# A change to a kernel

A Trainium2 kernel in raw Bass for eight cores. Each change is traced through the code before it is run; then its result is given, and at the end why.

## The inputs

From the reference program:

~~~python
D_MODEL = 1024
BATCH = 16
SEQ = 2048
DEPTH = 1
RET_HEADS = 4
RET_DK = 128
RET_DV = 256
RET_CHUNK = 128
NSA_HEADS = 8
NSA_KV_GROUPS = 2
NSA_GROUP_HEADS = NSA_HEADS // NSA_KV_GROUPS
NSA_DK = 64
CMP_BLOCK = 32
CMP_STRIDE = 16
CMP_HIDDEN = 256
SEL_BLOCK = 64
SEL_TOPK = 8
WINDOW = 512
D_FF = 2816
CONV_W = 3
EPS = 1e-6
NEG = -1e30
FORCE = 1e9
IN_SIZES = (RET_HEADS * RET_DK, RET_HEADS * RET_DK, RET_HEADS * RET_DV, RET_HEADS * RET_DV,
            NSA_HEADS * NSA_DK,
            NSA_KV_GROUPS * NSA_DK, NSA_KV_GROUPS * NSA_DK, NSA_KV_GROUPS * NSA_DK,
            NSA_KV_GROUPS * NSA_DK, NSA_KV_GROUPS * NSA_DK, NSA_KV_GROUPS * NSA_DK,
            3 * NSA_HEADS, D_MODEL, D_MODEL)
N_IN = sum(IN_SIZES)
def setup_inputs(seed: int = 0) -> dict:
    key = jax.random.key(seed)
    ks = jax.random.split(key, 24)
    f32 = jnp.float32
    def nrm(k, shape, fan_in):
        return jax.random.normal(k, shape, f32) * (fan_in ** -0.5)
    def gain(k, shape):
        return 1.0 + 0.01 * jax.random.normal(k, shape, f32)
    L = DEPTH
    return {
        "x": jax.random.normal(ks[0], (BATCH, SEQ, D_MODEL), f32),
        "norm_mix": gain(ks[1], (L, D_MODEL)),
        "w_in": nrm(ks[2], (L, D_MODEL, N_IN), D_MODEL),
        "ret_gn_g": gain(ks[3], (L, RET_HEADS * RET_DV)),
        "cmp_pos_k": 0.02 * jax.random.normal(ks[4], (L, CMP_BLOCK, NSA_DK), f32),
        "cmp_w1_k": nrm(ks[5], (L, CMP_BLOCK * NSA_DK, CMP_HIDDEN), CMP_BLOCK * NSA_DK),
        "cmp_b1_k": 0.01 * jax.random.normal(ks[6], (L, CMP_HIDDEN), f32),
        "cmp_w2_k": nrm(ks[7], (L, CMP_HIDDEN, NSA_DK), CMP_HIDDEN),
        "cmp_pos_v": 0.02 * jax.random.normal(ks[8], (L, CMP_BLOCK, NSA_DK), f32),
        "cmp_w1_v": nrm(ks[9], (L, CMP_BLOCK * NSA_DK, CMP_HIDDEN), CMP_BLOCK * NSA_DK),
        "cmp_b1_v": 0.01 * jax.random.normal(ks[10], (L, CMP_HIDDEN), f32),
        "cmp_w2_v": nrm(ks[11], (L, CMP_HIDDEN, NSA_DK), CMP_HIDDEN),
        "w_ret_o": nrm(ks[12], (L, RET_HEADS * RET_DV, D_MODEL), RET_HEADS * RET_DV),
        "w_nsa_o": nrm(ks[13], (L, NSA_HEADS * NSA_DK, D_MODEL), NSA_HEADS * NSA_DK),
        "w_out": nrm(ks[14], (L, D_MODEL, D_MODEL), D_MODEL),
        "norm_ffn": gain(ks[15], (L, D_MODEL)),
        "w_up": nrm(ks[16], (L, D_MODEL, 2 * D_FF), D_MODEL),
        "conv_w": nrm(ks[17], (L, CONV_W, D_FF), CONV_W),
        "conv_b": 0.01 * jax.random.normal(ks[18], (L, D_FF), f32),
        "w_down": nrm(ks[19], (L, D_FF, D_MODEL), D_FF),
        "norm_final": gain(ks[20], (D_MODEL,)),
    }
~~~

## The kernel

This version passes the check below. Parts that the changes do not touch are left out, as marked.

~~~python
import contextlib
import numpy as np
import ml_dtypes
import concourse.bass as bass
import concourse.mybir as mybir
from concourse.bass_utils import run_bass_kernel_spmd
F32 = mybir.dt.float32
BF16 = mybir.dt.bfloat16
ALU = mybir.AluOpType
AF = mybir.ActivationFunctionType
AXX = mybir.AxisListType.X
S_LEN = 2048
D = 1024
DFF = 2816
NFC = DFF // 128
# ... lines 16 to 19 left out
TT = 256
NSEQ = 2
NTOK = NSEQ * S_LEN
NTL = NTOK // TT
TPS = S_LEN // TT
class Lane:
    def __init__(self, eng, own=None):
# ... lines 27 to 30 left out
    def wait_ge(self, sem, value):
        if value > self.seen.get(sem.name, 0):
            self.seen[sem.name] = value
            self.e.wait_ge(sem, value)
    def settle(self, ins):
        self.n += 1
        ins.then_inc(self.own, 1)
        self.e.wait_ge(self.own, self.n)
def ordinals(order, *kinds):
    out = {}
    for lab in order:
        if lab[0] in kinds:
            out[lab] = len(out) + 1
    return out
def running(order, kinds, of):
    out = [0]
    for lab in order:
        if lab[0] in kinds:
# ... lines 49 to 66 left out
    qaug = np.zeros((2, 4, 4, S_LEN))
# ... lines 68 to 98 left out
class Prog:
# ... lines 100 to 103 left out
    def din(self, name, shape, dt=F32):
        self.in_names.append(name)
        return self.nc.dram_tensor(name, list(shape), dt, kind="ExternalInput").ap()
    def sb(self, name, shape, dt):
        self.uid += 1
        return self.st.enter_context(self.nc.sbuf_tensor(f"s{self.uid}_{name}", list(shape), dt))
    def sem(self, name):
        return self.sst.enter_context(self.nc.semaphore(name))
    def build(self):
# ... lines 113 to 127 left out
        self.w1 = [self.din("w1k", [2048, 256]), self.din("w1v", [2048, 256])]
        self.w2 = [self.din("w2k", [256, 64]), self.din("w2v", [256, 64])]
# ... lines 130 to 136 left out
        self.x1_scr = nc.dram_tensor("x1_scr", [NTOK, D], F32, kind="Internal").ap()
        self.ma_scr = nc.dram_tensor("ma_scr", [128, 8 * NTOK], BF16, kind="Internal").ap()
        self.mav = self.ma_scr.rearrange("p (c n) -> p c n", c=8)
        self.hT_scr = nc.dram_tensor("hT_scr", [128, 8, NTOK], BF16, kind="Internal").ap()
        self.wup_scr = nc.dram_tensor("wup_scr", [NFC, 128, 2048], BF16, kind="Internal").ap()
# ... lines 142 to 146 left out
        self.wgb_scr = nc.dram_tensor("wgb_scr", [128, 8192], BF16, kind="Internal").ap()
        self.wout_scr = nc.dram_tensor("wout_scr", [128, 8192], BF16, kind="Internal").ap()
        self.vs_scr = nc.dram_tensor("vs_scr", [128, NTOK // 128, 130], BF16, kind="Internal").ap()
        self.vw_scr = nc.dram_tensor("vw_scr", [128, NTOK // 128, 130], BF16, kind="Internal").ap()
        with contextlib.ExitStack() as st, contextlib.ExitStack() as sst:
            self.st, self.sst = st, sst
            self.banks = [st.enter_context(nc.psum_tensor(f"psf{i}", [128, 512], F32)) for i in range(7)]
# ... lines 154 to 156 left out
            self.SG = self.sb("SG", [128, NTOK // 128, 24], F32)
# ... lines 158 to 165 left out
            self.CR = [self.AR[:, 16384 + k * 4096:20480 + k * 4096].rearrange("p (g n) -> p g n", g=2) for k in range(2)]
# ... lines 167 to 173 stand in the diff
                self.pass_a()
# ... lines 175 to 190 left out
        self.xt = [self.sb(f"xt{i}", [128, D], F32) for i in range(4)]
# ... lines 192 to 197 left out
            lane.wait_ge(self.s_load[j], 16 * ((upto - j + 7) // 8))
    def load_cr(self, eng, s, k):
# ... lines 200 to 208 stand in the diff
        for p in pairs:
            w = self.w1s[k][:, p, nch * 128:(nch + 1) * 128]
            q = 2 * (p % 8)
            if p < 8:
                ins = eng.matmul(dst, lhsT=w, rhs=cr[:, :, :, q, :], start=(p == 0), stop=False, skip_group_check=True)
            else:
                eng.matmul(dst[:, :, :, 0:15], lhsT=w, rhs=cr[:, :, :, q, 1:16], start=False, stop=(p == 15), skip_group_check=True)
                ins = eng.matmul(dst[:, :, 0:TPS - 1, 15], lhsT=w, rhs=cr[:, :, 1:TPS, q, 0], start=False, stop=(p == 15), skip_group_check=True)
        return ins
    def pass_a(self):
        nc = self.nc
        ident, psb, banks = self.ident, self.psb, self.banks
        xt, xn, ss, junk, mhalf = self.xt, self.xn, self.ss, self.junk, self.mhalf
        lg = np.log1p(-np.exp2(-5.0 - np.arange(4, dtype=np.float64)))
        decay = [float(np.exp(lg[h] * 128)) for h in range(4)]
        gen = banks[0:3]
# ... lines 225 to 234 left out
        hTs = [self.sb(f"hTA{b}", [128, 8, TT], BF16) for b in range(2)]
# ... lines 236 to 246 left out
        maT = self.sb("maT", [128, 8, TT], BF16)
# ... lines 248 to 250 left out
        on = self.sb("on4", [128, D], F32)
        stt = self.sb("stt", [128, 4, 6], F32)
        mv = self.sb("mv", [128, 4, 4], F32)
        SG = self.SG
        w2 = self.w2s
# ... lines 256 to 258 left out
        hidT = [self.sb(f"hidT{k}", [128, 2, 2, 127], BF16) for k in range(2)]
# ... lines 260 to 265 left out
        order = [("sq", k // 2, k % 2) for k in range(4)]
        halves = [project(t) for t in range(2)]
# ... lines 268 to 273 left out
        for t in range(NTL):
# ... lines 275 to 291 left out
            for i, lab in enumerate(core):
                order.append(lab)
                upto = ((i + 1) * len(fill) + len(core) - 1) // len(core)
                order += fill[n:upto]
# ... lines 296 to 303 stand in the diff
        gen_dve = running(order, GEN, {"q": 1, "g": 1, "ya": 1, "pos": 1})
        ti = ordinals(order, "tr", "rot", "zt")
# ... lines 306 to 310 left out
        s_x = [self.sem(f"r_x{i}") for i in range(4)]
        s_sq, s_rs, s_xn = self.sem("r_sq"), self.sem("r_rs"), self.sem("r_xn")
        s_tr, s_ta, s_td = self.sem("r_tr"), self.sem("r_ta"), self.sem("r_td")
        s_gen, s_ga, s_gd = self.sem("r_gen"), self.sem("r_ga"), self.sem("r_gd")
# ... lines 315 to 320 left out
        s_st, s_h, s_kv = self.sem("r_st"), [self.sem(f"r_h{i}") for i in range(2)], [self.sem(f"r_kv{i}") for i in range(2)]
        def pe_body(eng):
            pe = Lane(eng)
            def gen_bank(lab):
                i = gi[lab]
                if i > 3:
                    pe.wait_ge(s_ga, gen_act[i - 3])
                    pe.wait_ge(s_gd, gen_dve[i - 3])
                return gen[(i - 1) % 3]
# ... lines 330 to 335 left out
            for lab in order:
# ... lines 337 to 406 left out
                elif kind == "pos":
                    k, nch = lab[2], lab[3]
                    bank = gen_bank(lab)
                    pe.wait_ge(self.s_w1, 32)
                    pe.wait_ge(s_pb, 2)
                    for p in range(16):
# ... lines 413 to 427 stand in the diff
                                ins = eng.matmul(bank[g * 64:(g + 1) * 64, 0:127], lhsT=w2[0][:, nch, :], rhs=hidT[0][:, nch, g, :], start=(nch == 0), stop=(nch == 1), skip_group_check=True)
# ... lines 429 to 470 left out
        def act_body(eng):
            act = Lane(eng, s_act)
            for lab in order:
# ... lines 474 to 519 left out
                elif kind == "val":
                    sub = lab[2]
                    act.wait_ge(s_one, 1)
                    act.wait_ge(s_kv[b], 48 * (t // 2))
# ... lines 524 to 540 stand in the diff
                    act.wait_ge(s_R, ki[lab])
                    act.wait_ge(s_po, n + 1)
                    eng.copy(out=Rb[:].rearrange("p h e -> p (h e)"), in_=R[:].rearrange("p h e -> p (h e)")).then_inc(s_Rb, 1)
# ... lines 544 to 703 left out
        def sp_body(eng):
# ... lines 705 to 720 left out
            for lab in order:
# ... lines 722 to 724 left out
                if lab == ("inner", NTL - 1, 0):
                    sp.wait_ge(s_gen, gi[("g", NTL - 1, 1, 1)])
                    self.landed(sp, self.n_load)
                    for b2 in range(2):
                        sp.wait_ge(s_kv[b2], 48 * 4)
                    for k in range(2):
                        eng.dma_start(out=self.w1s[k].rearrange("p q n -> p (q n)"), in_=self.w1_scr[k]).then_inc(self.s_w1, 16)
# ... lines 732 to 737 stand in the diff
                    eng.dma_start(out=xt[k % 4][:], in_=self.x[k * 128:(k + 1) * 128, :]).then_inc(s_x[k % 4], 16)
                elif kind == "tr" and lab[2] == 1:
                    sp.wait_ge(s_ta, tr_act[ti[lab]])
# ... lines 741 to 753 left out
        with nc.Block() as block:
            block.tensor(pe_body)
            block.scalar(act_body)
# ... lines 757 to 764 stand in the diff
        LAT = 0.2
        order, fin, free = [], {}, {"SP": 0.0, "PE": 0.0, "ACT": 0.0, "DVE": 0.0, "POOL": 0.0}
        waiting = []
# ... lines 768 to 804 left out
        def run(main, begin, end):
# ... lines 806 to 808 left out
            while any(s for k in kinds for s in k):
# ... lines 810 to 828 left out
                w, s, _ = pick
                did[w] += s[0][1]
                take(s.pop(0))
        def pairs_of(n):
            pairs = self.pairs[n]
# ... lines 834 to 840 stand in the diff
                masked = j == i or (sel == 0 and i >= 4 and j == i - 4)
# ... lines 842 to 868 left out
        def group(name, pieces, us, follow, engine, ev, ev_us, more=()):
            out = []
            for i in range(pieces):
                lab = name + (i,)
                last = i == pieces - 1
                others = [(ev, engine, ev_us, [lab])] + list(more) if last else []
                out.append((lab, us, follow if i == 0 else [], (name, ev), others))
            return out
# ... lines 877 to 897 left out
        def epilogue(n):
# ... lines 899 to 905 left out
            for cc in range(0, 8, 2):
                e += group(("no", n, cc), 1, 0.87, [("otrev", n, 0), ("otrev", n, 1), ("gbev", n, cc)], "DVE", ("noev", n, cc), 0.69,
                           [(("merge", n, cc), "POOL", 1.17, [("noev", n, cc)])])
            for sub in range(2):
# ... lines 910 to 922 stand in the diff
        for n in range(NTL):
            waiting.append((("ldm", n), "SP", 0.0, [("wo", n - 1, 1, 1, 1)] if n >= 1 else []))
            for sub in range(2):
                waiting.append((("ldx", n, sub), "SP", 0.0, [("woev", n - 1, sub, 0), ("woev", n - 1, sub, 1)] if n >= 1 else []))
            if n >= 1 and n + 1 < NTL:
                waiting.append((("ldq", n + 1), "SP", 0.0, [("A",) + p for p in self.pairs[n - 1]]))
# ... lines 929 to 939 stand in the diff
        return order
    def pass_b(self):
        nc = self.nc
        ident, SG, KCM, VCO = self.ident, self.SG, self.KCM, self.VCO
        wnq, wno = self.wnq, self.wno
        scb, gen, acc = self.banks[0:3], self.banks[3:6], [self.banks[6], self.bank7]
# ... lines 946 to 948 left out
        AROW = (slice(96, 100), slice(32, 36))
        KST = [[self.KV0[:, g * S_LEN:(g + 1) * S_LEN] for g in range(2)], [self.sb(f"KST1{g}", [128, S_LEN], BF16) for g in range(2)]]
        KWT = [[self.KV0[:, (2 + g) * S_LEN:(3 + g) * S_LEN] for g in range(2)], [self.sb(f"KWT1{g}", [128, S_LEN], BF16) for g in range(2)]]
        VS1 = [self.sb(f"VS1{s}", [128, 16, 2, 65], BF16) for s in range(NSEQ)]
        VW1 = [self.sb(f"VW1{s}", [128, 16, 2, 65], BF16) for s in range(NSEQ)]
# ... lines 954 to 960 stand in the diff
        far = self.sb("far", [128, 128], BF16)
        impB = self.sb("impB", [128, 512], BF16)
        hTs = [self.sb(f"hTB_{b}", [128, 8, TT], BF16) for b in range(3)]
        QTs = [[self.sb(f"QT{b}{g}", [128, 4, TT], BF16) for g in range(2)] for b in range(2)]
        maT = self.sb("maTN", [128, 8, TT], BF16)
# ... lines 966 to 971 left out
        rdc = [self.sb(f"rdc{i}", [128, 16], F32) for i in range(2)]
# ... lines 973 to 978 left out
        qaug = self.cd["c_qaug"].rearrange("a (r t) -> a r t", r=4)
        self.pairs = []
# ... lines 981 to 987 stand in the diff
            self.pairs.append(out)
        order = self.b_order()
        pi = ordinals(order, "A")
        xi = ordinals(order, "X")
        vi = ordinals(order, "C")
# ... lines 993 to 999 stand in the diff
                if lab[-1] == 0:
                    gs[lab[:-1]] = len(gs) + 1
# ... lines 1002 to 1009 stand in the diff
        noi = ordinals(order, "noev")
# ... lines 1011 to 1014 left out
        last_pair = {n: max(pi[("A",) + p] for p in self.pairs[n]) for n in range(NTL)}
        s_act, s_dve = self.sem("a_act"), self.sem("a_dve")
        s_c, s_zero = self.sem("a_c"), self.sem("a_zero")
        s_h = [self.sem(f"a_h{i}") for i in range(3)]
        s_x = [self.sem(f"a_x{i}") for i in range(2)]
        s_m, s_wb = self.sem("a_m"), self.sem("a_wb")
        s_ks = [self.sem(f"a_ks{i}") for i in range(NSEQ)]
        s_qa = [self.sem(f"a_qa{i}") for i in range(2)]
        s_gen, s_ga, s_gd = self.sem("a_gen"), self.sem("a_ga"), self.sem("a_gd")
        s_cm, s_ct = self.sem("a_cm"), self.sem("a_ct")
        s_sc, s_exp, s_mask, s_pv = self.sem("a_sc"), self.sem("a_exp"), self.sem("a_mask"), self.sem("a_pv")
        s_fin, s_add, s_nso, s_mer = self.sem("a_fin"), self.sem("a_add"), self.sem("a_nso"), self.sem("a_mer")
        s_o = [self.sem(f"a_o{i}") for i in range(2)]
        def pe_body(eng):
            pe = Lane(eng)
            def gen_bank(g):
                i = gs[g]
                if i > 3:
                    was = g_list[i - 4]
                    ev = self.qev(*was[1:]) if was[0] == "q" else (reader[was[0]],) + was[1:]
                    if ev in ga:
                        pe.wait_ge(s_ga, ga[ev])
                    else:
# ... lines 1038 to 1044 stand in the diff
                        pe.wait_ge(s_ga, ga[ev])
                    else:
                        pe.wait_ge(s_gd, gd[ev])
            pe.wait_ge(s_zero, 1)
            for lab in order:
                kind, n = lab[0], lab[1]
                b = n % 2
                g_id = lab[:-1]
                if kind == "q":
# ... lines 1054 to 1060 stand in the diff
                    if dr == 1:
                        ins.then_inc(s_gen, 1)
                elif kind == "gb":
                    cc, dc = lab[2], lab[3]
                    bank = gen_bank(g_id)
                    pe.wait_ge(s_wb, 16)
                    for kc in range(8):
# ... lines 1068 to 1105 stand in the diff
                    pe.wait_ge(s_cm, cmi[("c_mask", n, sub)])
                    src = cpe[sub]
# ... lines 1108 to 1112 left out
                elif kind == "c_selT":
                    sub = lab[2]
                    bank = gen_bank(g_id)
                    pe.wait_ge(s_ct, cti[("c_top", n, sub)])
# ... lines 1117 to 1123 stand in the diff
                    pe.wait_ge(s_ks[s], 16 * 12)
                    pe.wait_ge(s_gd, gd[("c_sel", n, sub)])
                    pe.wait_ge(s_exp, p - 3)
                    eng.matmul(scb[(p - 1) % 3][:, :].rearrange("p (r t) -> p r t", r=4), lhsT=KT[0:KD[g], j * 128:(j + 1) * 128],
# ... lines 1128 to 1134 stand in the diff
                    V1 = (VS1 if sel else VW1)[s]
                    if j == j0:
# ... lines 1137 to 1169 left out
        def act_body(eng):
            act = Lane(eng, s_act)
            for lab in order:
# ... lines 1173 to 1179 stand in the diff
                        act.wait_ge(s_gen, ge[("c_pi", n - 1, sub)])
                        act.wait_ge(s_gen, ge[("c_po", n - 1, sub)])
                    eng.activation(out=cpe[sub][0:nb, g, :], in_=gen[(gs[src] - 1) % 3][0:nb, :], func=AF.Exp, scale=0.125).then_inc(s_ga, 1)
                elif kind == "qea":
                    rr = lab[2]
                    src = ("q", n, rr)
                    bank = gen[(gs[src] - 1) % 3]
                    act.wait_ge(s_gen, ge[src])
                    if n >= 2:
# ... lines 1189 to 1212 stand in the diff
                    act.wait_ge(s_gen, ge[src])
                    act.wait_ge(s_gd, gd[at_noi[m - 2]] if m > 2 else 0)
                    eng.activation(out=sgb[(m - 1) % 2][:], in_=gen[(gs[src] - 1) % 3][:, :], func=AF.Tanh, scale=0.5).then_inc(s_ga, 1)
# ... lines 1216 to 1220 left out
        def dve_body(eng):
# ... lines 1222 to 1232 left out
            for lab in order:
                kind, n = lab[0], lab[1]
                b = n % 2
                if kind == "qev":
# ... lines 1237 to 1240 left out
                    if n >= 2:
                        dve.wait_ge(s_sc, last_pair[n - 2])
                    for g in range(2):
                        ins = eng.tensor_copy(out=QTs[b][g][QROW[g], 2 * rr:2 * rr + 2, :], in_=bank[QROW[g], :].rearrange("p (a n) -> p a n", a=2))
# ... lines 1245 to 1251 stand in the diff
                    for g in range(2):
                        dve.wait_ge(s_ga, ga[("c_exp", n, sub, g)])
                    eng.tensor_tensor(out=pe3, in0=pe3, in1=cmask[0:nb, i * 128:(i + 1) * 128].unsqueeze(1).to_broadcast([nb, 8, 128]), op=ALU.mult).then_inc(s_cm, 1)
                elif kind == "c_imp":
# ... lines 1256 to 1264 left out
                    eng.tensor_tensor(out=it8[sub][:], in0=bank3[:, :, 1:33], in1=rdc[sub][:, 0:8].unsqueeze(2).to_broadcast([128, 8, 32]), op=ALU.mult).then_inc(s_gd, 1)
                elif kind == "c_o":
# ... lines 1267 to 1280 stand in the diff
                        dve.wait_ge(s_gen, ge[("c_selT", n - 1, sub)])
# ... lines 1282 to 1289 left out
                elif kind == "c_sel":
# ... lines 1291 to 1293 left out
                    for g in range(2):
                        ins = eng.tensor_copy(out=QTs[b][g][SROW[g], :, sub * 128:(sub + 1) * 128], in_=gen[(gs[src] - 1) % 3][SROW[g], 0:128].unsqueeze(1).to_broadcast([32, 4, 128]))
# ... lines 1296 to 1302 stand in the diff
                    pt3 = pt[:].rearrange("p (r t) -> p r t", r=4)
                    keep = caus if j == i else far
# ... lines 1305 to 1318 stand in the diff
                    sub = lab[2]
# ... lines 1320 to 1330 left out
                    eng.scalar_tensor_tensor(out=tmb[(m - 1) % 2][:], in0=sgb[(gbi[("gbev", n, cc)] - 1) % 2][:], scalar=1.0, in1=gen[(gs[src] - 1) % 3][:, :],
                                             op0=ALU.add, op1=ALU.mult).then_inc(s_gd, 1)
# ... lines 1333 to 1340 left out
        def pool_body(eng):
            pool = Lane(eng)
            for lab in order:
# ... lines 1344 to 1359 left out
                elif kind == "merge":
# ... lines 1361 to 1367 stand in the diff
            def load_keys(s, g, KT, d):
                src = self.k_scr.rearrange("p k n -> k p n")[d, g * 64:(g + 1) * 64, :]
                eng.dma_start(out=KT[s][g][QROW[g], :], in_=src[:, s * S_LEN:(s + 1) * S_LEN]).then_inc(s_ks[s], 16)
                eng.dma_start(out=KT[s][g][AROW[g], :], in_=self.cd["c_kaug"]).then_inc(s_ks[s], 16)
                if KT is KST:
# ... lines 1373 to 1437 stand in the diff
            block.tensor(pe_body)
# ... lines 1439 to 1442 left out
    def pass_f(self):
        nc = self.nc
        ident, psb, banks = self.ident, self.psb, self.banks
        xt, xn, ss, junk = self.xt, self.xn, self.ss, self.junk
        mhalf = self.mhalf
        wupB = self.sb("wupB", [128, 6, 2048], BF16)
        wups = self.wups + [wupB[:, i, :] for i in range(6)]
# ... lines 1450 to 1456 left out
        hTs = [self.sb(f"hTF{b}", [128, 8, TT], BF16) for b in range(2)]
# ... lines 1458 to 1462 left out
        order = [("sq", 0, 0), ("sq", 0, 1), ("xn", 0, 0), ("tr", 0, 0), ("xn", 0, 1), ("tr", 0, 1)]
# ... lines 1464 to 1489 left out
        for lab in order:
# ... lines 1491 to 1496 left out
        for lab in order:
# ... lines 1498 to 1510 left out
        s_x = [self.sem(f"f_x{i}") for i in range(4)]
# ... lines 1512 to 1514 left out
        s_o = [self.sem(f"f_o{i}") for i in range(2)]
# ... lines 1516 to 1639 left out
        def sp_body(eng):
            sp = Lane(eng)
            for k in range(2):
                eng.dma_start(out=xt[k][:], in_=self.x1_scr[k * 128:(k + 1) * 128, :]).then_inc(s_x[k], 16)
# ... lines 1644 to 1650 stand in the diff
                f1 = min(NFC, 4 * i + 4)
# ... lines 1652 to 1716 left out
~~~

## The check

Each version is built for the chip and then run in the instruction-level simulator with its race detector on. The run must end, and the outputs must be finite and agree with the reference within bounds. A version can fail by a data race, a semaphore race, a deadlock, NaN or inf, wrong values, a read of memory that it has not written, or a refusal by the build. The simulator fills memory that was never written with NaN and refuses most reads of bytes that still belong to an earlier tile.

## Change 1, to the kernel above

~~~diff
--- before.py
+++ after.py
@@ -167,7 +167,8 @@
             self.s_load = [self.sem(f"load{j}") for j in range(8)]
             self.s_wf = [self.sem(f"wf{j}") for j in range(22)]
             self.w_c, self.n_load = 36, 53
-            self.s_cr, self.s_kc, self.s_w1, self.s_wn = self.sem("cr"), self.sem("kc"), self.sem("w1"), self.sem("wn")
+            self.s_kc, self.s_w1, self.s_wn = self.sem("kc"), self.sem("w1"), self.sem("wn")
+            self.s_cr = [[self.sem(f"cr{s}{k}") for k in range(2)] for s in range(NSEQ)]
             with contextlib.ExitStack() as st2, nc.psum_tensor("psbA", [128, 1024], BF16) as self.psb:
                 self.st = st2
                 self.alloc_x(2)
@@ -200,9 +201,9 @@
         for g in range(2):
             src = self.k_scr.rearrange("p k n -> k p n")[k, g * 64:(g + 1) * 64, :]
             src = src[:, s * S_LEN:(s + 1) * S_LEN]
-            eng.dma_start(out=self.CR[k][0:64, g, :], in_=src).then_inc(self.s_cr, 16)
+            eng.dma_start(out=self.CR[k][0:64, g, :], in_=src).then_inc(self.s_cr[s][k], 16)
             eng.dma_start(out=self.CR[k][64:128, g, :].rearrange("p (t x) -> p t x", t=TPS)[:, :, 0:240],
-                          in_=src.rearrange("p (t x) -> p t x", t=TPS)[:, :, 16:256]).then_inc(self.s_cr, 16)
+                          in_=src.rearrange("p (t x) -> p t x", t=TPS)[:, :, 16:256]).then_inc(self.s_cr[s][k], 16)
     def hidden(self, eng, bank, k, nch, pairs):
         cr = self.CR[k].rearrange("p g (t q c) -> p g t q c", t=TPS, q=16)
         dst = bank[:, 0:256].rearrange("p (g t c) -> p g t c", g=2, t=TPS)
@@ -296,8 +297,10 @@
                 n = max(n, upto)
         t = NTL - 1
         order += [("pos", t, k, nch) for k in range(2) for nch in range(2)]
-        order += [("rot", t, 1)] + [("ya", t, cc) for cc in range(4)]
-        order += [("hid", t, k, nch) for k in range(2) for nch in range(2)] + [("cmp", t, 0), ("cmp", t, 1)]
+        for s in range(NSEQ):
+            order += [("hid", t, s, k, nch) for k in range(2) for nch in range(2)] + [("cmp", t, s, k) for k in range(2)]
+            if s == 0:
+                order += [("rot", t, 1)] + [("ya", t, cc) for cc in range(4)]
         GEN = ("q", "k", "v", "g", "ga", "key", "val", "ya", "pos", "hid", "cmp")
         gi = ordinals(order, *GEN)
         gen_act = running(order, GEN, {"q": 1, "k": 1, "v": 1, "g": 1, "ga": 1, "key": 1, "val": 1, "hid": 1, "cmp": 1})
@@ -413,15 +416,15 @@
                         ins = eng.matmul(bank[:, 0:2], lhsT=self.w1s[k][:, p, nch * 128:(nch + 1) * 128], rhs=posb[k][:, 2 * p:2 * p + 2], start=(p == 0), stop=(p == 15))
                     ins.then_inc(s_gen, 1)
                 elif kind == "hid":
-                    k, nch = lab[2], lab[3]
+                    s, k, nch = lab[2:]
                     bank = gen_bank(lab)
-                    pe.wait_ge(self.s_cr, 128)
+                    pe.wait_ge(self.s_cr[s][k], 64)
                     self.hidden(eng, bank, k, nch, range(16)).then_inc(s_gen, 1)
                 elif kind == "cmp":
-                    k = lab[2]
+                    s, k = lab[2:]
                     bank = gen_bank(lab)
                     self.landed(pe, self.w_c + 4)
-                    pe.wait_ge(s_ga, gen_act[gi[("hid", t, k, 1)]])
+                    pe.wait_ge(s_ga, gen_act[gi[("hid", t, s, k, 1)]])
                     for g in range(2):
                         for nch in range(2):
                             if k == 0:
@@ -524,17 +527,19 @@
                     eng.copy(out=vst[b][:, :, sub, :, 0:64], in_=bank[:, 0:256].rearrange("p (w g d) -> p w g d", w=2, g=2))
                     eng.activation(out=SG[:, 2 * t + sub, :], in_=bank[:, 256:280], func=AF.Sigmoid).then_inc(s_ga, 1)
                 elif kind == "hid":
-                    k, nch = lab[2], lab[3]
+                    s, k, nch = lab[2:]
                     act.wait_ge(s_gd, gen_dve[gi[("pos", t, k, 1)]])
+                    if s == 1:
+                        act.wait_ge(s_gen, gi[("cmp", t, 0, k)])
                     eng.activation(out=hidT[k][:, nch, :, :], in_=bank[:, 0:256].rearrange("p (g c) -> p g c", g=2)[:, :, 0:127], func=AF.Gelu_apprx_tanh, bias=self.cb1[k][:, nch:nch + 1]).then_inc(s_ga, 1)
                 elif kind == "cmp":
-                    k = lab[2]
+                    s, k = lab[2:]
                     act.wait_ge(self.s_kc, 128)
                     for g in range(2):
                         if k == 0:
-                            ins = eng.copy(out=self.KCM[0][g][g * 64:(g + 1) * 64, 0:127], in_=bank[g * 64:(g + 1) * 64, 0:127])
+                            ins = eng.copy(out=self.KCM[s][g][g * 64:(g + 1) * 64, 0:127], in_=bank[g * 64:(g + 1) * 64, 0:127])
                         else:
-                            ins = eng.copy(out=self.VCO[0][g][0:127, 0:64], in_=bank[0:127, g * 64:(g + 1) * 64])
+                            ins = eng.copy(out=self.VCO[s][g][0:127, 0:64], in_=bank[0:127, g * 64:(g + 1) * 64])
                     ins.then_inc(s_ga, 1)
                 elif kind == "kv" and lab[3] == 1:
                     n = 2 * t + lab[2]
@@ -732,6 +737,12 @@
                         self.load_cr(eng, 0, k)
                     eng.dma_start(out=self.AR[:, 0:4096], in_=self.wnq_scr).then_inc(self.s_wn, 16)
                     eng.dma_start(out=self.AR[:, 4096:8192], in_=self.wno_scr).then_inc(self.s_wn, 16)
+                elif lab in (("hid", NTL - 1, 0, 1, 0), ("rot", NTL - 1, 1)):
+                    k = 0 if kind == "hid" else 1
+                    sp.wait_ge(s_gen, gi[("hid", NTL - 1, 0, k, 1)])
+                    for b2 in range(2):
+                        sp.wait_ge(s_kv[b2], 48 * (NTL // 2))
+                    self.load_cr(eng, 1, k)
                 if kind == "sq" and t >= 2:
                     k = 2 * t + lab[2]
                     sp.wait_ge(s_xn, k - 3)
@@ -757,8 +768,11 @@
             block.vector(dve_body)
             block.gpsimd(pool_body)
             block.sync(sp_body)
+    def at(self, n, sub):
+        s, i = ((1, 15 - n), (0, n))[sub]
+        return s, i, 16 * s + i
     def qev(self, n, rr):
-        return ("qea" if n == 0 or (n - 1) % TPS < 4 else "qev", n, rr)
+        return ("qea" if rr == 0 else "qev", n, rr)
     def b_order(self):
         LA = 3
         SLACK = 0.3
@@ -834,7 +848,7 @@
             a, c = [], []
             for p in pairs:
                 _, sub, g, sel, j = p
-                i = 2 * (n % TPS) + sub
+                i = self.at(n, sub)[1]
                 m = len(self.plist)
                 self.plist.append(p)
                 j0 = 0 if sel else max(0, i - 4)
@@ -910,13 +924,6 @@
                 for half in range(2):
                     e += group(("wo", n, sub, half), 2, 0.86, [("merge", n, 6)], "DVE", ("woev", n, sub, half), 0.69)
             return [gb, e]
-        def compress():
-            out = []
-            for k in range(2):
-                for nch in range(2):
-                    out += group(("hid", 1, k, nch), 2, 0.85, [], "ACT", ("hidev", 1, k, nch), 1.6)
-                out += group(("cmp", 1, k), 1, 0.5, [("hidev", 1, k, 0), ("hidev", 1, k, 1)], "ACT", ("cmpev", 1, k), 0.6)
-            return out
         self.plist, self.dlist = [], []
         order += [("ldh", 0), ("ldq", 0), ("ldh", 1), ("ldq", 1)]
         run([], prologue(0), [])
@@ -929,11 +936,8 @@
             if n + 2 < NTL:
                 waiting.append((("ldh", n + 2), "SP", 0.0, [("gb", n - 1, 6, 1), ("q", n - 1, 1, 1)] if n >= 1 else []))
             begin, end = prologue(n + 1) if n + 1 < NTL else [], epilogue(n - 1) if n else []
-            if n == 3:
-                end.append(compress())
-                waiting.append((("ldw", 8), "SP", 0.0, [("hid", 1, 1, 1, 1)]))
-            if n == TPS:
-                waiting.append((("ldw", 12), "SP", 0.0, [("A",) + p for p in self.pairs[TPS - 1]]))
+            if 4 <= n < 8:
+                waiting.append((("ldw", n), "SP", 0.0, []))
             run(pairs_of(n), begin, end)
         run([], [], epilogue(NTL - 1))
         settle_others(1e9)
@@ -954,7 +958,6 @@
         wgb = self.sb("wgb", [128, 8, D], BF16)
         wout = self.sb("wout", [128, 8, D], BF16)
         w2 = self.w2s
-        hidT = self.sb("hidT", [128, 2, 2, 127], BF16)
         xt = [self.sb(f"xt{i}", [128, D], F32) for i in range(2)]
         cmask = self.sb("cmask", [128, 2048], BF16)
         caus = self.sb("caus", [128, 128], BF16)
@@ -981,7 +984,7 @@
         for n in range(NTL):
             out = []
             for sub in range(2):
-                i = 2 * (n % TPS) + sub
+                i = self.at(n, sub)[1]
                 for g in range(2):
                     out += [(n, sub, g, 0, j) for j in range(max(0, i - 4), i + 1)]
                     out += [(n, sub, g, 1, j) for j in range(0, i + 1)]
@@ -993,7 +996,7 @@
         di = ordinals(order, "D")
         si = ordinals(order, "S")
         mi = ordinals(order, "B")
-        GEN = {"q": 2, "gb": 2, "wo": 2, "hid": 2, "cmp": 1, "no": 1, "otr": 1, "c_score": 1, "c_pi": 1, "c_po": 1, "c_selT": 1}
+        GEN = {"q": 2, "gb": 2, "wo": 2, "no": 1, "otr": 1, "c_score": 1, "c_pi": 1, "c_po": 1, "c_selT": 1}
         gs, ge = {}, {}
         for lab in order:
             if lab[0] in GEN:
@@ -1002,8 +1005,8 @@
                 if lab[-1] == GEN[lab[0]] - 1:
                     ge[lab[:-1]] = len(ge) + 1
         g_list = list(gs)
-        reader = {"c_score": "c_exp", "c_pi": "c_imp", "c_po": "c_o", "c_selT": "c_sel", "gb": "gbev", "no": "noev", "wo": "woev", "otr": "otrev", "hid": "hidev", "cmp": "cmpev"}
-        ga = ordinals(order, "c_exp", "qea", "gbev", "hidev", "cmpev")
+        reader = {"c_score": "c_exp", "c_pi": "c_imp", "c_po": "c_o", "c_selT": "c_sel", "gb": "gbev", "no": "noev", "wo": "woev", "otr": "otrev"}
+        ga = ordinals(order, "c_exp", "qea", "gbev")
         gd = ordinals(order, "qev", "c_imp", "c_o", "c_sel", "noev", "woev", "otrev")
         cmi = ordinals(order, "c_mask")
         cti = ordinals(order, "c_top")
@@ -1038,7 +1041,7 @@
                         pe.wait_ge(s_gd, gd[ev])
                 return gen[(i - 1) % 3]
             def q_ready(n):
-                pe.wait_ge(s_qa[n % 2], 32 * (n // 2 + 1))
+                pe.wait_ge(s_qa[n % 2], 64 * (n // 2 + 1))
                 for rr in range(2):
                     ev = self.qev(n, rr)
                     if ev in ga:
@@ -1054,7 +1057,7 @@
                     rr, dr = lab[2], lab[3]
                     bank = gen_bank(g_id)
                     pe.wait_ge(self.s_wn, 32)
-                    pe.wait_ge(s_h[n % 3], 16 * (n // 3 + 1))
+                    pe.wait_ge(s_h[n % 3], 32 * (n // 3 + 1))
                     for kc in range(8):
                         ins = eng.matmul(bank[:, dr * TT:(dr + 1) * TT], lhsT=wnq[:, kc, 2 * rr + dr, :, :].rearrange("p g d -> p (g d)"), rhs=hTs[n % 3][:, kc, :],
                                          start=(kc == 0), stop=(kc == 7))
@@ -1068,38 +1071,17 @@
                         ins = eng.matmul(bank[:, dc * TT:(dc + 1) * TT], lhsT=wgb[:, kc, (cc + dc) * 128:(cc + dc + 1) * 128], rhs=hTs[n % 3][:, kc, :], start=(kc == 0), stop=(kc == 7))
                     if dc == 1:
                         ins.then_inc(s_gen, 1)
-                elif kind == "hid":
-                    k, nch, piece = lab[2:]
-                    bank = gen_bank(g_id)
-                    pe.wait_ge(self.s_cr, 256)
-                    ins = self.hidden(eng, bank, k, nch, range(8 * piece, 8 * piece + 8))
-                    if piece == 1:
-                        ins.then_inc(s_gen, 1)
-                elif kind == "cmp":
-                    k = lab[2]
-                    bank = gen_bank(g_id)
-                    pe.wait_ge(s_ga, ga[("hidev", 1, k, 1)])
-                    for g in range(2):
-                        for nch in range(2):
-                            if k == 0:
-                                ins = eng.matmul(bank[g * 64:(g + 1) * 64, 0:127], lhsT=w2[0][:, nch, :], rhs=hidT[:, nch, g, :], start=(nch == 0), stop=(nch == 1), skip_group_check=True)
-                            else:
-                                ins = eng.matmul(bank[0:127, g * 64:(g + 1) * 64], lhsT=hidT[:, nch, g, :], rhs=w2[1][:, nch, :], start=(nch == 0), stop=(nch == 1), skip_group_check=True)
-                    ins.then_inc(s_gen, 1)
                 elif kind == "c_score":
                     sub, g = lab[2], lab[3]
-                    s, i = n // TPS, 2 * (n % TPS) + sub
+                    s, i, _ = self.at(n, sub)
                     nb = min(127, 8 * i + 8)
                     bank = gen_bank(g_id)
                     q_ready(n)
-                    if s == 1:
-                        pe.wait_ge(s_ga, ga[("cmpev", 1, 0)])
-                        pe.wait_ge(s_ga, ga[("cmpev", 1, 1)])
                     eng.matmul(bank[0:nb, :].rearrange("p (r t) -> p r t", r=4), lhsT=KCM[s][g][0:KD[g], 0:nb],
                                rhs=QTs[b][g][0:KD[g], :, sub * 128:(sub + 1) * 128], start=True, stop=True).then_inc(s_gen, 1)
                 elif kind in ("c_pi", "c_po"):
                     sub = lab[2]
-                    s, i = n // TPS, 2 * (n % TPS) + sub
+                    s, i, _ = self.at(n, sub)
                     nb = min(127, 8 * i + 8)
                     c0, c1 = (64, 97) if kind == "c_pi" else (0, 64)
                     bank = gen_bank(g_id)
@@ -1117,7 +1099,7 @@
                     eng.matmul(bank[0:96, 0:128], lhsT=SELB[sub][:, :], rhs=ident[:, :], start=True, stop=True).then_inc(s_gen, 1)
                 elif kind == "A":
                     _, _, sub, g, sel, j = lab
-                    s = n // TPS
+                    s = self.at(n, sub)[0]
                     p = pi[lab]
                     KT = (KST if sel else KWT)[s][g]
                     q_ready(n)
@@ -1128,7 +1110,7 @@
                                rhs=QTs[b][g][0:KD[g], :, sub * 128:(sub + 1) * 128], start=True, stop=True).then_inc(s_sc, 1)
                 elif kind == "C":
                     _, _, sub, g, sel, j = lab
-                    s, i = n // TPS, 2 * (n % TPS) + sub
+                    s, i, _ = self.at(n, sub)
                     j0 = 0 if sel else max(0, i - 4)
                     p = vi[lab]
                     d = di[("D",) + lab[1:5]]
@@ -1173,7 +1155,7 @@
                 kind, n = lab[0], lab[1]
                 if kind == "c_exp":
                     sub, g = lab[2], lab[3]
-                    nb = min(127, 8 * (2 * (n % TPS) + sub) + 8)
+                    nb = min(127, 8 * self.at(n, sub)[1] + 8)
                     src = ("c_score",) + lab[1:]
                     act.wait_ge(s_gen, ge[src])
                     if n >= 1:
@@ -1189,24 +1171,6 @@
                         act.wait_ge(s_sc, last_pair[n - 2])
                     for g in range(2):
                         ins = eng.copy(out=QTs[n % 2][g][QROW[g], 2 * rr:2 * rr + 2, :], in_=bank[QROW[g], :].rearrange("p (a n) -> p a n", a=2))
-                    ins.then_inc(s_ga, 1)
-                elif kind == "hidev":
-                    k, nch = lab[2], lab[3]
-                    src = ("hid",) + lab[1:]
-                    act.wait_ge(s_gen, ge[src])
-                    if k == 1:
-                        act.wait_ge(s_gen, ge[("cmp", 1, 0)])
-                    eng.activation(out=hidT[:, nch, :, :], in_=gen[(gs[src] - 1) % 3][:, 0:256].rearrange("p (g c) -> p g c", g=2)[:, :, 0:127], func=AF.Gelu_apprx_tanh, bias=self.cb1[k][:, nch:nch + 1]).then_inc(s_ga, 1)
-                elif kind == "cmpev":
-                    k = lab[2]
-                    src = ("cmp",) + lab[1:]
-                    bank = gen[(gs[src] - 1) % 3]
-                    act.wait_ge(s_gen, ge[src])
-                    for g in range(2):
-                        if k == 0:
-                            ins = eng.copy(out=KCM[1][g][g * 64:(g + 1) * 64, 0:127], in_=bank[g * 64:(g + 1) * 64, 0:127])
-                        else:
-                            ins = eng.copy(out=VCO[1][g][0:127, 0:64], in_=bank[0:127, g * 64:(g + 1) * 64])
                     ins.then_inc(s_ga, 1)
                 elif kind == "gbev":
                     src, m = ("gb",) + lab[1:], gbi[lab]
@@ -1245,7 +1209,7 @@
                     ins.then_inc(s_gd, 1)
                 elif kind == "c_mask":
                     sub = lab[2]
-                    i = 2 * (n % TPS) + sub
+                    i = self.at(n, sub)[1]
                     nb = min(127, 8 * i + 8)
                     pe3 = cpe[sub][0:nb, :, :].rearrange("p g (r t) -> p (g r) t", r=4)
                     dve.wait_ge(s_c, 64)
@@ -1267,14 +1231,14 @@
                     sub = lab[2]
                     src = ("c_po",) + lab[1:]
                     bank3 = gen[(gs[src] - 1) % 3][:, :].rearrange("p (h d) -> p h d", h=8)
-                    dve.settle(eng.tensor_tensor(out=rdc[sub][:, 8:16], in0=SG[:, 2 * n + sub, 0:8], in1=rdc[sub][:, 0:8], op=ALU.mult))
+                    dve.settle(eng.tensor_tensor(out=rdc[sub][:, 8:16], in0=SG[:, self.at(n, sub)[2], 0:8], in1=rdc[sub][:, 0:8], op=ALU.mult))
                     dve.wait_ge(s_gen, ge[src])
                     if n >= 2:
                         dve.wait_ge(s_nso, nsi[("nso", n - 2, sub)])
                     eng.tensor_tensor(out=ONSs[b][sub][:], in0=bank3, in1=rdc[sub][:, 8:16].unsqueeze(2).to_broadcast([128, 8, 64]), op=ALU.mult).then_inc(s_gd, 1)
                 elif kind == "c_top":
                     sub = lab[2]
-                    i = 2 * (n % TPS) + sub
+                    i = self.at(n, sub)[1]
                     im, sb_ = imps[sub], SELB[sub]
                     dve.wait_ge(s_gd, gd[("c_imp", n, sub)])
                     if n >= 1:
@@ -1296,7 +1260,7 @@
                     ins.then_inc(s_gd, 1)
                 elif kind == "B":
                     _, _, sub, g, sel, j = lab
-                    i = 2 * (n % TPS) + sub
+                    i = self.at(n, sub)[1]
                     p = xi[("X",) + lab[1:]]
                     pt = pe_[(p - 1) % 6]
                     dve.wait_ge(s_exp, p)
@@ -1305,14 +1269,14 @@
                     eng.tensor_tensor(out=pt3, in0=pt3, in1=keep[:].unsqueeze(1).to_broadcast([128, 4, 128]), op=ALU.mult).then_inc(s_mask, 1)
                 elif kind == "D":
                     _, _, sub, g, sel = lab
-                    i = 2 * (n % TPS) + sub
+                    i = self.at(n, sub)[1]
                     d = di[lab]
                     goff = (8 if sel else 16) + g * 4
                     rd = rdd[(d - 1) % 4]
                     psv3 = acc[(d - 1) % 2][:, 0:260].rearrange("p (r c) -> p r c", r=4)
                     dve.wait_ge(s_pv, vi[("C", n, sub, g, sel, i)])
                     dve.settle(eng.reciprocal(out=rd[:], in_=psv3[:, :, 64]))
-                    dve.settle(eng.tensor_tensor(out=rd[:], in0=rd[:], in1=SG[:, 2 * n + sub, goff:goff + 4], op=ALU.mult))
+                    dve.settle(eng.tensor_tensor(out=rd[:], in0=rd[:], in1=SG[:, self.at(n, sub)[2], goff:goff + 4], op=ALU.mult))
                     dve.wait_ge(s_add, d - 2)
                     eng.tensor_tensor(out=ft[(d - 1) % 2][:], in0=psv3[:, :, 0:64], in1=rd[:].unsqueeze(2).to_broadcast([128, 4, 64]), op=ALU.mult).then_inc(s_fin, 1)
                 elif kind == "otrev":
@@ -1361,7 +1325,7 @@
                     cc = lab[2]
                     m = noi[("noev", n, cc)]
                     pool.wait_ge(s_gd, gd[("noev", n, cc)])
-                    pool.wait_ge(s_m, 16 * (n + 1))
+                    pool.wait_ge(s_m, 32 * (n + 1))
                     eng.tensor_tensor(out=maT[:, cc:cc + 2, :], in0=tmb[(m - 1) % 2][:].rearrange("p (a n) -> p a n", a=2), in1=maT[:, cc:cc + 2, :], op=ALU.add).then_inc(s_mer, 1)
         def sp_body(eng):
             sp = Lane(eng)
@@ -1373,65 +1337,59 @@
                     eng.dma_start(out=KT[s][g][SROW[g], :], in_=self.cd["c_ehot"]).then_inc(s_ks[s], 16)
             def load_values(s, V, scr):
                 eng.dma_start(out=V[s][:].rearrange("p k g d -> p k (g d)"), in_=scr[:, s * 16:(s + 1) * 16, :]).then_inc(s_ks[s], 16)
-            eng.dma_start(out=hTs[0][:], in_=self.hT_scr[:, :, 0:TT]).then_inc(s_h[0], 16)
+            def halves(dst, scr, n, sem):
+                for sub in range(2):
+                    c0 = self.at(n, sub)[2] * 128
+                    eng.dma_start(out=dst[:, :, sub * 128:(sub + 1) * 128], in_=scr[:, :, c0:c0 + 128]).then_inc(sem, 16)
+            def positions(n):
+                for sub in range(2):
+                    c0 = self.at(n, sub)[1] * 128
+                    for g in range(2):
+                        eng.dma_start(out=QTs[n % 2][g][AROW[g], :, sub * 128:(sub + 1) * 128], in_=qaug[g * 4:(g + 1) * 4, :, c0:c0 + 128]).then_inc(s_qa[n % 2], 16)
+            halves(hTs[0], self.hT_scr, 0, s_h[0])
             sp.wait_ge(s_zero, 1)
-            for g in range(2):
-                eng.dma_start(out=QTs[0][g][AROW[g], :, :], in_=qaug[g * 4:(g + 1) * 4, :, 0:TT]).then_inc(s_qa[0], 16)
+            positions(0)
             eng.dma_start(out=cmask[0:127, :], in_=self.cd["c_cmask"]).then_inc(s_c, 16)
             for dst, src in ((caus, "c_caus"), (far, "c_far"), (impB, "c_impB")):
                 eng.dma_start(out=dst[:], in_=self.cd[src]).then_inc(s_c, 16)
-            for g in range(2):
-                load_keys(0, g, KWT, 3)
-                load_keys(0, g, KST, 2)
-            load_values(0, VW1, self.vw_scr)
-            load_values(0, VS1, self.vs_scr)
-            eng.dma_start(out=hTs[1][:], in_=self.hT_scr[:, :, TT:2 * TT]).then_inc(s_h[1], 16)
+            for s in (1, 0):
+                for g in range(2):
+                    load_keys(s, g, KWT, 3)
+                    load_keys(s, g, KST, 2)
+                load_values(s, VW1, self.vw_scr)
+                load_values(s, VS1, self.vs_scr)
+            halves(hTs[1], self.hT_scr, 1, s_h[1])
+            eng.dma_start(out=wgb[:].rearrange("p k n -> p (k n)"), in_=self.wgb_scr).then_inc(s_wb, 16)
+            eng.dma_start(out=wout[:].rearrange("p k n -> p (k n)"), in_=self.wout_scr).then_inc(s_wb, 16)
             for lab in order:
                 kind, n = lab[0], lab[1]
-                b = n % 2
-                if lab == ("ldx", 0, 0):
-                    eng.dma_start(out=wgb[:].rearrange("p k n -> p (k n)"), in_=self.wgb_scr).then_inc(s_wb, 16)
-                    eng.dma_start(out=wout[:].rearrange("p k n -> p (k n)"), in_=self.wout_scr).then_inc(s_wb, 16)
-                elif lab in (("ldx", 1, 0), ("ldx", 1, 1)):
-                    self.load_cr(eng, 1, lab[2])
-                elif kind == "ldx" and n in (3, 4):
-                    load_keys(1, lab[2], (KWT, KST)[n - 3], 6 - n)
-                elif lab == ("ldx", 5, 0):
-                    load_values(1, VW1, self.vw_scr)
-                elif lab == ("ldx", 5, 1):
-                    load_values(1, VS1, self.vs_scr)
                 if kind == "ldw":
-                    if n == 8:
-                        sp.wait_ge(s_gen, ge[("hid", 1, 1, 1)])
-                    else:
-                        sp.wait_ge(s_sc, last_pair[TPS - 1])
-                    for fc in range(n - (8 if n == 8 else 4), n, 2):
-                        for f in (fc, fc + 1):
-                            eng.dma_start(out=self.wups[f], in_=self.wup_scr[f]).then_inc(self.s_wf[f], 16)
-                if kind == "ldx":
-                    k = 2 * n + lab[2]
-                    sp.wait_ge(s_o[k % 2], 16 * (k // 2))
-                    eng.dma_start(out=xt[k % 2][:], in_=self.x[k * 128:(k + 1) * 128, :]).then_inc(s_x[k % 2], 16)
+                    for f in (2 * n - 8, 2 * n - 7):
+                        eng.dma_start(out=self.wups[f], in_=self.wup_scr[f]).then_inc(self.s_wf[f], 16)
+                elif kind == "ldx":
+                    sub = lab[2]
+                    r0 = self.at(n, sub)[2] * 128
+                    sp.wait_ge(s_o[sub], 16 * n)
+                    eng.dma_start(out=xt[sub][:], in_=self.x[r0:r0 + 128, :]).then_inc(s_x[sub], 16)
                 elif kind == "ldm":
                     if n >= 1:
                         sp.wait_ge(s_gen, ge[("wo", n - 1, 1, 1)])
-                    eng.dma_start(out=maT[:], in_=self.mav[:, :, n * TT:(n + 1) * TT]).then_inc(s_m, 16)
+                    halves(maT, self.mav, n, s_m)
                 elif kind == "ldh" and n >= 2:
                     if n >= 3:
                         sp.wait_ge(s_gen, ge[("gb", n - 3, 6)])
                         sp.wait_ge(s_gen, ge[("q", n - 3, 1)])
-                    eng.dma_start(out=hTs[n % 3][:], in_=self.hT_scr[:, :, n * TT:(n + 1) * TT]).then_inc(s_h[n % 3], 16)
+                    halves(hTs[n % 3], self.hT_scr, n, s_h[n % 3])
                 elif kind == "ldq" and n >= 1:
-                    pos0 = (n % TPS) * TT
                     if n >= 2:
                         sp.wait_ge(s_sc, last_pair[n - 2])
-                    for g in range(2):
-                        eng.dma_start(out=QTs[b][g][AROW[g], :, :], in_=qaug[g * 4:(g + 1) * 4, :, pos0:pos0 + TT]).then_inc(s_qa[b], 16)
+                    positions(n)
                 elif kind == "woev":
-                    k = 2 * n + lab[2]
-                    if gd[lab] == max(gd[("woev", n, lab[2], h)] for h in range(2)):
+                    sub = lab[2]
+                    r0 = self.at(n, sub)[2] * 128
+                    if gd[lab] == max(gd[("woev", n, sub, h)] for h in range(2)):
                         sp.wait_ge(s_gd, gd[lab])
-                        eng.dma_start(out=self.x1_scr[k * 128:(k + 1) * 128, :], in_=xt[k % 2][:]).then_inc(s_o[k % 2], 16)
+                        eng.dma_start(out=self.x1_scr[r0:r0 + 128, :], in_=xt[sub][:]).then_inc(s_o[sub], 16)
             for k in range(2):
                 sp.wait_ge(s_o[k], 16 * NTL)
         with nc.Block() as block:
@@ -1644,7 +1602,7 @@
             eng.dma_start(out=gff[:], in_=self.g_ffn_row).then_inc(s_g, 16)
             for dst, src in ((cw, self.convw), (cb, self.convb), (gfin, self.g_fin)):
                 eng.dma_start(out=dst[:], in_=src).then_inc(s_c, 16)
-            for fc in range(12, NFC):
+            for fc in range(8, NFC):
                 eng.dma_start(out=wups[fc], in_=self.wup_scr[fc]).then_inc(self.s_wf[fc], 16)
             wd = self.wdn_scr.rearrange("(f p) n -> p f n", p=128)
             for i in range(6):
~~~

### Trace

1. Hunks in order.
- The single `s_cr` becomes `s_cr[s][k]`, and `load_cr` increments it.
- Pass A's tail order gains `hid`/`cmp` for s=1, and `rot`/`ya` move between the two sequences.
- PE and ACT `hid`/`cmp` take `s`. ACT gains a WAR wait and writes `KCM[s]`, `VCO[s]`.
- SP gains two `load_cr(eng, 1, k)` points.
- New `at(n, sub)` and a new `qev` split.
- `b_order` loses `compress` and gets new `ldw` labels.
- Pass B loses `hidT`, `hid`, `cmp`, `hidev`, `cmpev` and their waits. Block, position and SG indices go through `at`.
- `s_h`, `s_m` double and `s_qa` doubles to 64. SP loads are rewritten.
- Pass F loads `wups` from 8 instead of 12.

2. `s_cr` counts. `load_cr` issues two DMAs for each of two g, so 4 × 16 = 64 on `s_cr[s][k]`. PE waits `self.s_cr[s][k], 64`. Each of the four semaphores gets exactly one load, so 64 means all landed, as the Trainium skill's DMA page requires of a full count. The names `cr00`…`cr11` are distinct in `Lane.seen`.

3. Does the s=1 load overwrite `CR[k]` under s=0's matmuls? The tail order is pos×4, hid(0,0,0), hid(0,0,1), hid(0,1,0), hid(0,1,1), cmp(0,0), cmp(0,1), rot, ya×4, hid(1,…)×4, cmp(1,…)×2. At ("hid",15,0,1,0) SP has k=0 and waits `gi[("hid", 15, 0, 0, 1)]`, the last reader of `CR[0]`. At rot, k=1 and the wait names hid(0,1,1), the last reader of `CR[1]`. `hidden` returns its last matmul, and the skill's TensorE page says matmuls complete in program order. The overwrite is ordered.

4. Is `k_scr` for sequence 1 written when read? SP waits `s_kv[b2], 48 * (NTL // 2)` = 384 on both. ACT's `48 * (t // 2)` shows 48 per tile of that parity, eight tiles each: 384 is the full count. The lines issuing the last stores are left out. The `val` projections that feed them come before this tail, so nothing printed puts such a store behind SP's wait.

5. Can this wait on SP close a cycle? SP stops at hid(0,1,0) until PE finishes hid(0,0,1), which needs `s_cr[0][0]`, issued at inner(15,0), and gen banks freed by ACT and DVE at earlier labels. PE's hid(1,0,·) needs a load SP issued two labels after hid(0,0,1). The later `ya` labels come after rot in SP's order as well. Each wait points back along the one order, so no cycle. The new branch is an `elif` of the inner branch, and the following `if kind == "sq"` chain is still reached.

6. `hidT[k]` reuse. s=1's activation overwrites what cmp(0,k) reads; ACT waits `s_gen, gi[("cmp", t, 0, k)]`. cmp(0,k) carries a `s_gen` increment, so the count is reached and means completion. PE's cmp(1,k) waits `gen_act[gi[("hid", t, 1, k, 1)]]`, which covers nch 0 too, as ACT increments in order. The shift of `ya` is carried by `ordinals` and `running`, both rebuilt from the new order.

7. `KCM[1]` and `VCO[1]` now receive ACT writes in pass A after `s_kc, 128`. Is that all eight initial loads? The loads are left out; 128 is eight DMAs, which fits two sequences, but this is not printed. The ACT rows and columns (`g*64:(g+1)*64`, cols 0:64 of VCO) are the data part, apart from the auxiliary columns. No conflict appears in printed lines.

8. `at`: n=0 gives (1,15,31) and (0,0,0); n=7 gives (1,8,24) and (0,7,7); n=15 gives (1,0,16) and (0,15,15). Every block 0..31 appears once. SG index, `x` rows, `x1_scr` rows, `hT_scr` and `ma_scr` columns all use the third value; masks and `qaug` use the second; K/V use the first. D waits `vi[("C", n, sub, g, sel, i)]`, whose last j is i in `self.pairs`. For sub 0, nb shrinks over n: from 127 to 8; `c_exp`, `c_mask`, `c_score` and `c_pi`/`c_po` all derive nb from the same i, so stale rows of `cpe` are not read.

9. Pass B counts. `halves` issues two DMAs: 32 per tile. PE's q wait is `32 * (n // 3 + 1)`: n=0 gives 32, n=7 gives 96, n=15 gives 192. Merge waits 32(n+1). `positions` issues four: 64, and `q_ready` waits `64 * (n // 2 + 1)`. Could a later tile's increments meet an earlier wait? ldh n waits for gb and q of n-3, ldm for wo of n-1, ldq for `last_pair[n-2]`; each follows the consumer's wait. Slice shapes agree: [128,8,128] both sides, and [4,4,128] for `qaug`.

10. `xt[sub]`: k=2n+sub gave k%2=sub, k//2=n, so `s_o[sub], 16 * n` and the final `16 * NTL` are unchanged counts. The DVE reader is left out; the old formula gives identical numbers.

11. Key loads for s=1 now come early. Per s: (2+3)×2+2 = 12 DMAs, matching `16 * 12`. `KST1`, `KWT1`, `VS1[1]`, `VW1[1]` are separate tensors. If zeroing touches `KST1`, is it before SP's load? SP waits `s_zero, 1` first; which memsets that covers is left out.

12. Does tile 0 read scratch not yet landed, now that it takes token block 31? `hT_scr` and `ma_scr` are stored in pass A under semaphores local to it (`r_…`), and pass B's printed body never waits on them. A version free of races can order those stores only by waiting inside pass A; those closing lines are left out. `k_scr` and the values are covered by step 4. `wgb`, `wout` move a little earlier within pass B, with no printed pass B event that produced their source.

13. `qev`: rr=0 goes to ACT, rr=1 to DVE, for every n. Both handlers wait the q matmuls and `last_pair[n-2]` when n≥2. Their outputs are `2*rr:2*rr+2`, disjoint. For n=0 the zeroed QT is ordered because PE waits `s_zero` before any q matmul. `gen_bank` and `q_ready` both call `self.qev`, so they wait on the matching counter.

14. `wups`. Labels n=4..7 load f = 0,1 … 6,7. The old code loaded 0..7 after sequence 1's `hid` while wnq and wno were live, so those slots are the w1/CR part of AR. Their readers are now all in pass A, before the Block ends. 8..11 used to wait for `last_pair[TPS - 1]`; now pass F loads them after pass B, and `range(8, NFC)` gives each `s_wf[f]` one increment. Nothing is loaded twice or missed.

15. Removed waits: `c_score` drops `cmpev` waits for s=1. The writer now is pass A's ACT, earlier than pass B's Block. No printed consumer still names `hid`, `cmp`, `hidev` or `cmpev` in pass B, and GEN and `reader` drop them together. SBUF shrinks in pass B, and three semaphores are added.

16. Weighing: no fault found in printed lines. The riskiest new access is the second filling of `CR[k]` in pass A, closed by `sp.wait_ge(s_gen, gi[("hid", NTL - 1, 0, k, 1)])` with the `s_kv` waits. The residue is in left-out lines: s=1 memsets and the pass A tail. Were one to bite, a data race would be met first. The forecast is a pass.

Verdict before the run: it passes the check (chance of passing: 82 in 100).

### Result

The version passed the check. It also gave the right result on a Trainium2 chip.

## Why change 1 passed

A near version failed with a semaphore race:

~~~text
SemaphoreRace: PE (I-7308) waits for semaphore $130 cr >= 192, which can be met by SP (I-10726) (incremented it to 144), SP (I-10727) (incremented it to 160), SP (I-10728) (incremented it to 176), SP (I-10729) (incremented it to 192) and also by SP (I-10731) (incremented it to 208), SP (I-10732) (incremented it to 224), SP (I-10733) (incremented it to 240), SP (I-10734) (incremented it to 256): on hardware the wait may pass after either.
~~~

From that version to this one:

~~~diff
--- before.py
+++ after.py
@@ -168,5 +168,6 @@
             self.s_wf = [self.sem(f"wf{j}") for j in range(22)]
             self.w_c, self.n_load = 36, 53
-            self.s_cr, self.s_kc, self.s_w1, self.s_wn = self.sem("cr"), self.sem("kc"), self.sem("w1"), self.sem("wn")
+            self.s_kc, self.s_w1, self.s_wn = self.sem("kc"), self.sem("w1"), self.sem("wn")
+            self.s_cr = [[self.sem(f"cr{s}{k}") for k in range(2)] for s in range(NSEQ)]
             with contextlib.ExitStack() as st2, nc.psum_tensor("psbA", [128, 1024], BF16) as self.psb:
                 self.st = st2
@@ -201,7 +202,7 @@
             src = self.k_scr.rearrange("p k n -> k p n")[k, g * 64:(g + 1) * 64, :]
             src = src[:, s * S_LEN:(s + 1) * S_LEN]
-            eng.dma_start(out=self.CR[k][0:64, g, :], in_=src).then_inc(self.s_cr, 16)
+            eng.dma_start(out=self.CR[k][0:64, g, :], in_=src).then_inc(self.s_cr[s][k], 16)
             eng.dma_start(out=self.CR[k][64:128, g, :].rearrange("p (t x) -> p t x", t=TPS)[:, :, 0:240],
-                          in_=src.rearrange("p (t x) -> p t x", t=TPS)[:, :, 16:256]).then_inc(self.s_cr, 16)
+                          in_=src.rearrange("p (t x) -> p t x", t=TPS)[:, :, 16:256]).then_inc(self.s_cr[s][k], 16)
     def hidden(self, eng, bank, k, nch, pairs):
         cr = self.CR[k].rearrange("p g (t q c) -> p g t q c", t=TPS, q=16)
@@ -418,5 +419,5 @@
                     s, k, nch = lab[2:]
                     bank = gen_bank(lab)
-                    pe.wait_ge(self.s_cr, 64 * (2 * s + k + 1))
+                    pe.wait_ge(self.s_cr[s][k], 64)
                     self.hidden(eng, bank, k, nch, range(16)).then_inc(s_gen, 1)
                 elif kind == "cmp":
~~~

The easiest place to break is the second filling of `CR[k]`. What keeps it right is one semaphore per load: `self.load_cr(eng, 1, k)` increments `self.s_cr[s][k]`, four DMAs of 16 make 64, and PE waits `pe.wait_ge(self.s_cr[s][k], 64)`. No other load can supply that count. The old contents are guarded by `sp.wait_ge(s_gen, gi[("hid", NTL - 1, 0, k, 1)])`.

The near version kept one `s_cr` and waited `64 * (2 * s + k + 1)`. For s=1, k=0 that is 192, the wait in the message. SP's printed calls of `load_cr` run s=0, k=0; s=0, k=1; s=1, k=0; s=1, k=1, and each adds 64. So I-10726 to I-10729, which raise `cr` to 192, are the s=1, k=0 load, and I-10731 to I-10734, which raise it to 256, are the s=1, k=1 load. Before the latter, SP's branch waits for the `s_kv` stores and, on PE, only for s=0's last `hid` on k=1, which precedes hid(1,0,0) in PE's order. It does not wait for the k=0 load, so both loads can be in flight at that wait.

The deciding rule comes from the Trainium skill's DMA page, and the message agrees: DMAs in flight that share a semaphore can fill each other's count, so PE could read `CR[0]` before it landed. No chip run of the near version is shown.

The trace in hindsight. The forecast was right. Step 2 decided it: each of four semaphores gets exactly one load, so 64 means all landed; step 3 closed the overwrite.

Step 5 is false in one number: "a load SP issued two labels after hid(0,0,1)". The k=0 load is issued at hid(0,1,0), one label after hid(0,0,1); the k=1 load is issued at `rot`, three labels after hid(0,1,1). The no-cycle finding stands.

Steps 7, 11 and 12 rested on left-out lines: the `s_kc` loads, the memsets under `s_zero`, and the end of pass A. Step 4 also rested on left-out lines, those that issue the last stores counted by `s_kv`. The pass settles these for the checker, and the right result was also seen on the chip.

To carry over. When a reused buffer gets a second DMA load, check whether another load on the same semaphore, one whose increments the consumer's wait does not count, is ordered after neither that wait nor the increments it counts. Without such an order, a cumulative threshold does not tell which load supplied the count.
